# A change to a kernel

A Trainium2 kernel in Tile for eight cores. Each change is traced through the code before it is run; then its result is given, and at the end why.

## The inputs

From the reference program:

~~~python
D_MODEL = 1024
BATCH = 1
SEQ = 1024
DEPTH = 1
N_MEM = 256
RWKV_HEAD = 64
RWKV_WIDTH = D_MODEL
RWKV_HEADS = RWKV_WIDTH // RWKV_HEAD
DECAY_LORA = 64
AAA_LORA = 64
VRES_LORA = 32
RWKV_GN_EPS = 64e-5
CONV_WIDTH = D_MODEL
CONV_KERNEL = 31
LN_EPS = 1e-5
MEM_HEADS = 4
MEM_WIDTH = D_MODEL
MEM_HEAD_DIM = MEM_WIDTH // MEM_HEADS
N_BRANCH = 3
RMS_EPS = 1e-6
SHIFT_SIZES = (RWKV_WIDTH, RWKV_WIDTH, RWKV_WIDTH, DECAY_LORA, AAA_LORA)
REST_SIZES = (RWKV_WIDTH, 2 * CONV_WIDTH, CONV_WIDTH, MEM_WIDTH, MEM_WIDTH, N_BRANCH * D_MODEL)
RWKV_SHIFT = sum(SHIFT_SIZES)
N_IN = RWKV_SHIFT + sum(REST_SIZES)
kernel_name = "hybrid_rwkv7_conformer_memxattn_gated"
_first_inputs = setup_float32
_narrow_inputs = setup_float32
~~~

The reference program's inputs, by name, type and shape, before any split over the cores:

~~~text
x: bfloat16 [1, 1024, 1024]
mem: bfloat16 [1, 256, 1024]
g_norm: bfloat16 [1, 1024]
w_in: bfloat16 [1, 1024, 12416]
mu_shift: bfloat16 [1, 3200]
w0: bfloat16 [1, 1024]
w_decay_up: bfloat16 [1, 64, 1024]
a0: bfloat16 [1, 1024]
w_aaa_up: bfloat16 [1, 64, 1024]
k_k: bfloat16 [1, 1024]
k_a: bfloat16 [1, 1024]
r_k: bfloat16 [1, 16, 64]
gn_g: bfloat16 [1, 1024]
gn_b: bfloat16 [1, 1024]
w_proj_rwkv: bfloat16 [1, 1024, 1024]
w_vres_down: bfloat16 [0, 1024, 32]
mu_vres: bfloat16 [0, 32]
v0: bfloat16 [0, 1024]
w_vres_up: bfloat16 [0, 32, 1024]
b_glu: bfloat16 [1, 2048]
w_dw: bfloat16 [1, 31, 1024]
b_dw: bfloat16 [1, 1024]
ln_g: bfloat16 [1, 1024]
ln_b: bfloat16 [1, 1024]
w_proj_conv: bfloat16 [1, 1024, 1024]
b_proj_conv: bfloat16 [1, 1024]
g_mem_norm: bfloat16 [1, 1024]
w_mem_kv: bfloat16 [1, 1024, 2048]
w_proj_mem: bfloat16 [1, 1024, 1024]
w_out: bfloat16 [1, 1024, 1024]
g_final: bfloat16 [1024]
~~~

## The kernel

This version passes the check below. Parts that the changes do not touch are left out, as marked.

~~~python
import numpy as np
import ml_dtypes
import concourse.bass as bass
from concourse import mybir
BF = mybir.dt.bfloat16
F32 = mybir.dt.float32
I32 = mybir.dt.int32
ACTF = mybir.ActivationFunctionType
ALU = mybir.AluOpType
# ... lines 10 to 16 stand in the diff
    s["r_k"] = (None, C8, None)
    s["w_dw"] = (None, None, C8)
    s["w_decay_up"] = (None, None, C8)
    s["w_aaa_up"] = (None, None, C8)
    return s
def _constants():
    i = np.arange(128)
    p, t = i[:, None] % 64, np.arange(64)[None, :]
    cols = [np.eye(128)]
    cols += [-1.0 * (p < t), 1.0 * (p <= t)]
    cols += [1.0 * (p < t), 1.0 * (p <= t)]
    cols.append(1.0 * (p // 2 == t // 2))
    for b in (2, 4, 8, 16, 32):
        cols.append(1.0 * ((p // (2 * b) == t // (2 * b)) & (p // b != t // b)))
    cols += [1.0 * (p == t)] * 8
# ... lines 32 to 38 stand in the diff
    V, S, G, T, SP = nc.vector, nc.scalar, nc.gpsimd, nc.tensor, nc.sync
# ... lines 40 to 46 stand in the diff
        tc.tile_pool(name="wp", bufs=1) as PP,
        tc.tile_pool(name="tmp", bufs=2) as PT,
        tc.tile_pool(name="pmm", bufs=3, space=bass.MemoryType.PSUM) as PMM,
        tc.tile_pool(name="pwk", bufs=4, space=bass.MemoryType.PSUM) as PWK,
        tc.tile_pool(name="pst", bufs=1, space=bass.MemoryType.PSUM) as PST,
    ):
        def one(shape, dt, name):
            return P1.tile(shape, dt, name=name)
        PE_cm = tc.tile_pool(name="early", bufs=1)
        PE_ = PE_cm.__enter__()
        PA_cm = tc.tile_pool(name="earlya", bufs=1)
        PA = PA_cm.__enter__()
        def earlya(shape, dt, name):
            return PA.tile(shape, dt, name=name)
        def early(shape, dt, name):
            return PE_.tile(shape, dt, name=name)
        def f32t(name="f32"):
            return PT.tile([128, 520], F32, name=name, tag="f32", bufs=4)[:, 0:512]
        def bft(name="bft"):
            return PT.tile([128, 512], BF, name=name, tag="bft", bufs=4)
        def mm_ps(name="mm"):
            return PMM.tile([128, 512], F32, name=name, tag="mm")
        def wk_ps(name="wk"):
            return PWK.tile([128, 512], F32, name=name, tag="wk")
        def rsqrt(out, v, shape, tag, iters=2):
            t0 = PT.tile(shape, F32, name=f"nr{tag}")
            y = PT.tile(shape, F32, name=f"ny{tag}")
            V.tensor_scalar(t0[:].bitcast(I32), v.bitcast(I32), 1, None, op0=ALU.logical_shift_right)
            V.tensor_scalar(y[:].bitcast(I32), t0[:].bitcast(I32), -1.0, float(0x5F3759DF), op0=ALU.mult, op1=ALU.add)
            for it in range(iters):
                V.tensor_tensor(t0[:], y[:], y[:], op=ALU.mult)
                V.scalar_tensor_tensor(t0[:], t0[:], -0.5, v, op0=ALU.mult, op1=ALU.mult)
                V.scalar_tensor_tensor(out if it == iters - 1 else y[:], t0[:], 1.5, y[:], op0=ALU.add, op1=ALU.mult)
        cst = one([128, NCST], BF, "cst_sb")
        identt = one([128, 128], BF, "ident_sb")
        S.dma_start(out=identt[:], in_=cst_d[:, 0:128])
        ident = identt[:]
        mB = cst[:, 128:256]
        mK = cst[:, 256:384]
        m2 = cst[:, 384:448]
        moff = {b: cst[:, 448 + 64 * n:512 + 64 * n] for n, b in enumerate((2, 4, 8, 16, 32))}
        I8 = cst[:, 768:1280]
        blk64 = cst[:, 1280:1408]
        onesk = cst[:, 1408:1536]
# ... lines 91 to 103 stand in the diff
        def load_x(j):
            SP.dma_start(out=xall[:, j, :], in_=ins["x"][0, j * 128:(j + 1) * 128, :])
        w3 = ins["w_in"][0].rearrange("(k p) n -> p k n", p=128)
        def load_w(name, off, width=128, eng=SP, mult=128, idx=None):
            w = PW.tile([128, 8, width], BF, name=name, tag=f"w{width}", bufs=(6 if width == 128 else 2))
            eng.dma_start(out=w[:], in_=w3[:, :, bass.ds((pid if idx is None else idx) * mult + off, width)])
# ... lines 110 to 132 stand in the diff
        mTl = memx[:, 6144:8192].rearrange("p (a b) -> p a b", b=256)
        qT = memx[:, 4096:5120].rearrange("p (a b) -> p a b", b=512)
        qTl = memx[:, 5120:6144].rearrange("p (a b) -> p a b", b=512)
        pT = memx[:, 6144:7168].rearrange("p (a b) -> p a b", b=512)
# ... lines 137 to 163 stand in the diff
            row(10, ins["gn_b"][:, :])
            row(11, ins["b_glu"][0].rearrange("(s c) -> s c", s=2)[:, bass.ds(pid * 128, 128)])
            row(13, ins["b_dw"][:, :])
            row(22, ins["g_mem_norm"][0].rearrange("(k p) -> k p", p=128))
            row(30, ins["ln_g"][0].rearrange("(k p) -> k p", p=128))
            row(38, ins["ln_b"][0].rearrange("(k p) -> k p", p=128))
            for i in range(8):
                n = 4 if i < 7 else 3
                G.dma_start(out=vrC[4 * i:4 * i + 4, 0:32 * n].rearrange("g (j c) -> g j c", c=32),
                            in_=ins["w_dw"][0, 4 * i:4 * i + n, :].rearrange("j (g c) -> g j c", c=32))
            ps = PMM.tile([128, 48], BF, name="vps", tag="mm")
            T.transpose(ps[:], vrB[:], ident[0:48, 0:48])
            V.tensor_copy(vecB[:], ps[:])
            ps = PMM.tile([128, 32], BF, name="vps", tag="mm")
            T.transpose(ps[:], vrC[:], ident[0:32, 0:32])
            V.tensor_scalar(vecC[:], ps[:], 0.5, None, op0=ALU.mult)
            V.tensor_scalar(vxB[:, 9:11], vecB[:, 9:11], 0.5, None, op0=ALU.mult)
            V.tensor_scalar(vxB[:, 11:12], vecB[:, 12:13], 0.5, None, op0=ALU.mult)
            V.tensor_scalar(rkb[:], blk64, vcol(8), 0.5, op0=ALU.mult, op1=ALU.mult)
        hT = PP.tile([128, 8, 1024], BF, name="hT", tag="wpB")
# ... lines 184 to 213 stand in the diff
                V.scalar_tensor_tensor(dd[:, 1, :], ident, r1, dd[:, 0, :], op0=ALU.mult, op1=ALU.subtract)
                for q in range(2):
                    pt = PWK.tile([128, 4, 128], F32, name="xtp", tag="wk")
                    for k in range(4):
                        for z in range(2):
                            T.matmul(pt[:, k, :], xt[:, (q * 4 + k) * 128:(q * 4 + k + 1) * 128], dd[:, z, :], start=(z == 0), stop=(z == 1))
                    gb = vcol(gcol + 4 * q, 4).unsqueeze(2).to_broadcast([128, 4, 128])
                    mf = f32t("mf")
                    m3 = mf[:].rearrange("p (a b) -> p a b", a=4)
# ... lines 223 to 231 stand in the diff
                T.matmul(p[:], w[:, k, wsl], hT[:, k, half * 512:(half + 1) * 512], start=(k == 0), stop=(k == 7))
            return p
        full = slice(0, 128)
        sh = {}
        carry = {}
        def shifted(nm, w, half, mi):
            p = proj(w, full, half)
            if half == 0:
                sh[nm] = (early if nm == "v" else earlya)([128, 1024], BF, f"sh_{nm}")
                carry[nm] = one([128, 1], F32, f"cy_{nm}")
            o = sh[nm]
            q = f32t("shq")
            S.activation(q[:], p[:], ACTF.Copy, scale=vxc(mi))
            h0 = half * 512
            V.scalar_tensor_tensor(o[:, h0 + 1:h0 + 512], p[:, 0:511], vcol(mi), q[:, 1:512], op0=ALU.mult, op1=ALU.add)
# ... lines 247 to 249 left out
            else:
                V.scalar_tensor_tensor(o[:, h0:h0 + 1], carry[nm][:], vcol(mi), q[:, 0:1], op0=ALU.mult, op1=ALU.add)
        Pp = earlya([128, 16, 65], BF, "Pp")
        invP = earlya([128, 16, 64], BF, "invP")
        tha = {}
        emid = one([128, 16], F32, "emid")
        rho = one([128, 16], F32, "rho")
# ... lines 257 to 259 left out
        zer = early([128, 128], BF, "zer")
        V.memset(zer[:], 0.0)
        sps = PST.tile([128, 72], F32, name="sps", tag="st")
        def sep():
# ... lines 264 to 269 stand in the diff
            z = mm_ps()
            T.matmul(z[:], lora[0:64, :], tw[:], start=True, stop=True)
            th = f32t("thw")
            S.activation(th[:], z[:], ACTF.Tanh, bias=vxc(4), scale=0.5)
            z2 = mm_ps()
            T.matmul(z2[:], lora[64:128, :], sh["wa"][64:128, h0:h0 + 512], start=True, stop=True)
            tha[half] = f32t("tha")
            S.activation(tha[half][:], z2[:], ACTF.Tanh, bias=vxc(5), scale=0.5)
            V.tensor_scalar(th[:], th[:], -0.5 * EXPM05, -0.5 * EXPM05, op0=ALU.mult, op1=ALU.add)
            cum = f32t("cum")
            V.tensor_tensor_scan(cum[:], smask[:], th[:], 0.0, op0=ALU.mult, op1=ALU.add)
            cs = cum[:].rearrange("p (a b) -> p a b", b=64)
            mid = cs[:, :, 31:32]
            hh = slice(half * 8, half * 8 + 8)
            rel = PT.tile([128, 8, 65], F32, name="rel", tag="f32", bufs=4)
            V.tensor_tensor(rel[:, :, 1:65], cs, mid.to_broadcast([128, 8, 64]), op=ALU.subtract)
            V.tensor_scalar(rel[:, :, 0:1], mid, -1.0, None, op0=ALU.mult)
            S.activation(Pp[:, hh, :], rel[:], ACTF.Exp)
            S.activation(invP[:, hh, :], rel[:, :, 1:65], ACTF.Exp, scale=-1.0)
            S.activation(emid[:, hh].unsqueeze(2), mid, ACTF.Exp)
# ... lines 290 to 297 left out
        n2 = one([128, 16], F32, "n2")
        def b64(a):
            return a.rearrange("p (a b) -> p a b", b=64)
        def elementwise(half):
            hs = slice(half * 512, half * 512 + 512)
            ts = slice(half * 8, half * 8 + 8)
            r, k = sh["r"][:, hs], sh["k"][:, hs]
# ... lines 305 to 314 stand in the diff
            for h in range(2):
                sep()
                for j in range(8):
# ... lines 318 to 324 stand in the diff
            nn = PT.tile([128, 8], F32, name="nn", tag="nn")
            V.tensor_scalar(nn[:], sp[:], 1e-24, None, op0=ALU.max)
            V.reciprocal(n2[:, ts], nn[:])
            G.tensor_tensor(rk_p[:, hs], r, k2[:], op=ALU.mult)
        ABR = [early([128, 8, 2, 64], BF, f"ABR{a}") for a in range(2)]
        AKR = [early([128, 8, 2, 64], BF, f"AKR{a}") for a in range(2)]
        def a_mats(half, g):
# ... lines 332 to 344 left out
            V.tensor_tensor(AKR[half][:, g * 4:g * 4 + 4].rearrange("s j x t -> s j (x t)"), pk[:], mK.unsqueeze(1).to_broadcast([128, 4, 128]), op=ALU.mult)
        def time_major(half):
            ts = slice(half * 8, half * 8 + 8)
            pa = PWK.tile([128, 2, 8, 64], BF, name="tma", tag="wk")
            pb = PWK.tile([128, 2, 8, 64], BF, name="tmb", tag="wk")
            for h in range(2):
                sep()
                idq = ident[HS[h], 64 * h:64 * h + 64]
# ... lines 353 to 363 left out
            V.tensor_tensor(TMB[:, ts, :], pa[:, 1], n2[:, ts].unsqueeze(2).to_broadcast([128, 8, 64]), op=ALU.mult)
        WU = early([128, 16, 128], BF, "WU")
        GTd = early([128, 16, 128], BF, "GTd")
        G.memset(GTd[:], 0.0)
        PbL = {}
        for b in (2, 4, 8, 16, 32):
            PbL[b] = earlya([128, 512], BF, f"Pb{b}")
            G.tensor_copy(PbL[b][:], I8)
        Yf = {}
        def c8(a):
            return a.unsqueeze(1).to_broadcast([128, 8, 64])
        def inverse(half):
            ab = ABR[half][:, :, 0, :]
            L0 = PT.tile([128, 8, 64], BF, name="L0", tag="Lm", bufs=4)
# ... lines 378 to 381 left out
            def mk(b):
                Lb[b] = PT.tile([128, 8, 64], BF, name="Lb", tag="Lm", bufs=4)
                G.tensor_tensor(Lb[b][:], ab, c8(moff[b]), op=ALU.mult)
# ... lines 385 to 388 left out
            for h in range(2):
                sep()
                for j in range(8):
                    T.transpose(px[HS[h], j, :], Y[HS[h], j * 64:(j + 1) * 64], ident[HS[h], 64 * h:64 * h + 64])
            S.copy(X[:], px[:].rearrange("p a b -> p (a b)"))
            yield
            for b in (2, 4, 8, 16, 32):
# ... lines 396 to 421 left out
                yield
# ... lines 423 to 430 left out
        def solve(half):
            Y = Yf[half]
            pw = [PWK.tile([128, 4, 128], F32, name="pw", tag="wk") for _ in range(2)]
# ... lines 434 to 440 left out
        def chunk_mats(half):
            ts = slice(half * 8, half * 8 + 8)
# ... lines 443 to 445 left out
            T.matmul(pg[:].rearrange("p a b -> p (a b)"), ident, I8, start=True, stop=False, skip_group_check=True)
            for h in range(2):
                sep()
                for j in range(8):
                    J = half * 8 + j
                    T.matmul(pg[HS[h], j, :], WU[HS[h], J, 0:64], TMB[HS[h], J, :], start=False, stop=True, skip_group_check=True)
# ... lines 452 to 457 left out
            V.tensor_tensor(rho[:, half * 8:half * 8 + n].unsqueeze(2), Pp[:, half * 8:half * 8 + n, 64:65], emid[:, half * 8 + 1:half * 8 + n + 1].unsqueeze(2), op=ALU.mult)
            rD[half] = early([128, 8, 64], F32, f"rD{half}")
            V.tensor_tensor(rD[half][:, 0:n, :], pd[:, 0:n, :], rho[:, half * 8:half * 8 + n].unsqueeze(2).to_broadcast([128, n, 64]), op=ALU.mult)
            for h in range(2):
                S.copy(GTd[HS[h], ts, 64 * h:64 * h + 64], pg[HS[h]])
            V.tensor_tensor(AR[:, ts, 1, :], pq[:], AR[:, ts, 1, :], op=ALU.add)
        Sx = [one([128, 64], BF, f"Sx{j}") for j in range(16)]
        sdone = set()
        def state(J):
# ... lines 467 to 471 left out
            V.scalar_tensor_tensor(Sx[J + 1][:], sps[:, 0:64], rho[:, J:J + 1], d, op0=ALU.mult, op1=ALU.add)
        og = one([128, 8, 128], BF, "og")
        bon = rk_p
        rg = og[:].rearrange("p a b -> p (a b)")
        def output(half):
            po = PWK.tile([128, 8, 64], F32, name="po", tag="wk")
            T.matmul(po[:].rearrange("p a b -> p (a b)"), zer[:], I8, start=True, stop=False, skip_group_check=True)
            for h in range(2):
                sep()
                for j in range(8):
                    J = half * 8 + j
                    T.matmul(po[HS[h], j, :], ABR[half][HS[h], j, 1, :], WU[HS[h], J, 64:128], start=False, stop=False, skip_group_check=True)
                    T.matmul(po[HS[h], j, :], AKR[half][HS[h], j, 1, :], TMV[HS[h], J, :], start=False, stop=False, skip_group_check=True)
                    if J > 0:
                        T.matmul(po[HS[h], j, :], AR[HS[h], J, 1, :], Sx[J][HS[h], :], start=False, stop=(j == 7), skip_group_check=True)
            yield
            sq = f32t("gsq")
            S.activation(sq[:], po[:].rearrange("p a b -> p (a b)"), ACTF.Square)
            st = PT.tile([128, 2, 8], F32, name="gst", tag="gst")
            V.tensor_reduce(st[:, 0, :], po[:], axis=AX.X, op=ALU.add)
            V.tensor_reduce(st[:, 1, :], b64(sq[:]), axis=AX.X, op=ALU.add)
            V.tensor_scalar(st[:], st[:], 1.0 / 64, None, op0=ALU.mult)
            mv = PT.tile([128, 8], F32, name="gmv", tag="gmv")
            V.tensor_tensor(mv[:], st[:, 0, :], st[:, 0, :], op=ALU.mult)
            V.tensor_tensor(mv[:], st[:, 1, :], mv[:], op=ALU.subtract)
            V.tensor_scalar(mv[:], mv[:], 0.0, 64e-5, op0=ALU.max, op1=ALU.add)
            rr = PT.tile([128, 8], F32, name="grr", tag="grr")
            rsqrt(rr[:], mv[:], [128, 8], "g", iters=2)
# ... lines 500 to 507 stand in the diff
                for j in range(8):
                    T.transpose(pt[HS[h], j * 64:(j + 1) * 64], nb[HS[h], j * 64:(j + 1) * 64], ident[HS[h], 64 * h:64 * h + 64])
            ob = bft("gob")
            V.tensor_scalar(ob[:], pt[:], vxc(9), vxc(10), op0=ALU.mult, op1=ALU.add)
            hs = slice(half * 512, half * 512 + 512)
            V.tensor_tensor(ob[:], ob[:], bon[:, hs], op=ALU.add)
            V.tensor_tensor(og[:, half * 4:half * 4 + 4, :].rearrange("p a b -> p (a b)"), ob[:], rg[:, hs], op=ALU.mult)
        def bonus(half):
            hs = slice(half * 512, half * 512 + 512)
            p = mm_ps("bon")
            T.matmul(p[:], rkb[:], rk_p[:, hs], start=True, stop=True)
            V.tensor_tensor(bon[:, hs], p[:], sh["v"][:, hs], op=ALU.mult)
        def chain(half):
            shifted("wa", wwa, half, 3)
            decay(half)
            yield
            shifted("k", ww["k"], half, 1)
            yield
            shifted("r", ww["r"], half, 0)
            yield
            shifted("v", ww["v"], half, 2)
            yield
            elementwise(half)
            yield "ew"
            a_mats(half, 0)
            yield
            a_mats(half, 1)
            yield
            inv = inverse(half)
            next(inv)
            time_major(half)
            yield
            nx = 0
            for _ in inv:
# ... lines 542 to 544 left out
                yield
            solve(half)
            bonus(half)
            yield
            chunk_mats(half)
            yield "chunk"
            for J in range(half * 8, half * 8 + (8 if half == 0 else 7)):
                while J > 0 and J - 1 not in sdone:
                    yield
                state(J)
                sdone.add(J)
                yield
            while ("rg", half) not in flags:
                yield
            yield from output(half)
        sd_c = one([128, 8, 3, 128], BF, "sd_c")
        sd_m = one([128, 8, 3, 128], BF, "sd_m")
        rv_c = one([128, 8, 3, 128], BF, "rv_c")
        rv_m = one([128, 8, 3, 128], BF, "rv_m")
# ... lines 564 to 568 left out
        def load_wp(nm, pool, tag):
            wp[nm] = pool.tile([128, 8, 1024], BF, name=nm, tag=tag)
            SP.dma_start(out=wp[nm][:], in_=ins[nm][0].rearrange("(k p) n -> p k n", p=128))
# ... lines 572 to 575 left out
        def merge(w, half, dst):
            p = proj(w, full, half)
            th = f32t("thg")
            S.activation(th[:], p[:], ACTF.Tanh, scale=0.5)
            V.tensor_scalar(dst, ph4(th), 1.0, None, op0=ALU.add)
        def w1():
            return PW.tile([128, 8, 128], BF, name="act", tag="w128", bufs=6)
        def fill():
            wgb = load_w("wgb", 5248)
            wga = load_w("wga", 4224)
            wcg = load_w("wcg", 6272)
            wm1 = load_w("wmrg1", 9344 + 1024)
            cx = PP.tile([128, 8192], BF, name="cx", tag="wpA")
            up = cx[:, 0:1056]
            up4 = cx[:, 1056:1056 + 4208].rearrange("p (g t) -> p g t", g=4)
            dgs = cx[:, 5632:5632 + 1024].rearrange("p (a b) -> p a b", a=32)
            G.tensor_tensor(dgs, vecC[:].unsqueeze(2).to_broadcast([128, 32, 32]), sel32.unsqueeze(1).to_broadcast([128, 32, 32]), op=ALU.mult)
            G.memset(up[:, 0:30], 0.0)
            G.memset(up[:, 1054:1056], 0.0)
            for half in range(2):
                pg = proj(wgb, full, half)
                th = f32t("thg")
                S.activation(th[:], pg[:], ACTF.Tanh, bias=vxc(11), scale=0.5)
                V.tensor_scalar(th[:], th[:], 1.0, None, op0=ALU.add)
                yield
                pa = proj(wga, full, half)
                V.scalar_tensor_tensor(up[:, 30 + half * 512:30 + half * 512 + 512], pa[:], vcol(11), th[:], op0=ALU.add, op1=ALU.mult)
                yield
# ... lines 604 to 610 stand in the diff
                S.activation(th[:], p[:], ACTF.Tanh, scale=0.5)
                V.scalar_tensor_tensor(hv(sd_c, half, 1), ph4(th), 1.0, ph4(p), op0=ALU.add, op1=ALU.mult)
                yield
            for half in range(2):
                merge(wm1, half, hv(sd_c, half, 2))
                yield
            for half in range(2):
                pc = mm_ps("conv")
                for i in range(8):
                    for g in range(4):
                        T.matmul(pc[32 * g:32 * g + 32, :], dgs[:, i * 4 + g, :], up4[:, g, half * 512 + 4 * i:half * 512 + 4 * i + 512], start=(i == 0), stop=(i == 7), skip_group_check=True)
                S.activation(hv(sd_c, half, 0), ph4(pc), ACTF.Identity, bias=vcol(13))
                yield
            load_wp("w_proj_conv", PP, "wpA")
            a2a(rv_c[:].rearrange("p r b t -> p r (b t)"), sd_c[:].rearrange("p r b t -> p r (b t)"))
            hd = pid // 2
            par = pid % 2
            h4 = hT[:].rearrange("p k (j t) -> p (k j) t", t=128)
            G.tensor_copy(hq, h4[:, :, bass.ds(par * 64, 64)])
            hqm = hq.rearrange("p (k j) t -> p k (j t)", k=8)
            wkv = ins["w_mem_kv"][0].rearrange("(k p) n -> p k n", p=128)
            wmk = PW.tile([128, 8, 256], BF, name="wmk", tag="w256", bufs=2)
            SP.dma_start(out=wmk[:], in_=wkv[:, :, bass.ds(hd * 256, 256)])
            wmv = PW.tile([128, 8, 256], BF, name="wmv", tag="w256", bufs=2)
            SP.dma_start(out=wmv[:], in_=wkv[:, :, bass.ds(hd * 256 + 1024, 256)])
            kmT = one([128, 2, 256], BF, "kmT")
            vmm = one([128, 2, 256], BF, "vmm")
            pk = mm_ps("pk")
            for d in range(2):
                for k in range(8):
                    for z, mm_ in enumerate((mT, mTl)):
                        T.matmul(pk[:, d * 256:d * 256 + 256], wmk[:, k, d * 128:d * 128 + 128], mm_[:, k, :], start=(k == 0 and z == 0), stop=(k == 7 and z == 1))
            kmTl = one([128, 2, 256], BF, "kmTl")
# ... lines 644 to 649 stand in the diff
                for k in range(8):
                    T.matmul(pk[:, d * 256:d * 256 + 256], mT[:, k, d * 128:d * 128 + 128], wmv[:, k, :], start=(k == 0), stop=(k == 7))
            S.copy(vmm[:].rearrange("p a b -> p (a b)"), pk[:])
            yield
            wmg = load_w("wmg", 8320, width=256, mult=256, idx=hd)
            for d in range(2):
                p = mm_ps("pq")
# ... lines 657 to 660 left out
                yield
            def attn(j):
                p = mm_ps("psc")
                for d in range(2):
                    js = slice(j * 128, (j + 1) * 128)
# ... lines 666 to 668 left out
                mx = PT.tile([128, 1], F32, name="mx", tag="mx")
                V.tensor_reduce(mx[:], p[:, 0:256], axis=AX.X, op=ALU.max)
                V.tensor_scalar(mx[:], mx[:], -1.0 / 16, None, op0=ALU.mult)
                ex = PT.tile([128, 256], F32, name="ex", tag="ex")
                sm = PT.tile([128, 1], F32, name="sm", tag="sm")
                S.activation(ex[:], p[:, 0:256], ACTF.Exp, bias=mx[:], scale=1.0 / 16, accum_out=sm[:])
                V.reciprocal(sm[:], sm[:])
                pr = PT.tile([128, 256], BF, name="pr", tag="pr")
                V.tensor_scalar(pr[:], ex[:], sm[:], 0.5, op0=ALU.mult, op1=ALU.mult)
                return pr
            def attn2(j, pr):
                pt = PMM.tile([128, 2, 128], BF, name="ptp", tag="mm")
# ... lines 681 to 686 stand in the diff
            for d in range(2):
                p = mm_ps("pmg")
                for k in range(8):
                    T.matmul(p[:], wmg[:, k, d * 128:d * 128 + 128], hqm[:, k, :], start=(k == 0), stop=(k == 7))
                th = f32t("thg")
                S.activation(th[:], p[:], ACTF.Tanh, scale=0.5)
                sg = bft("sgm")
                V.scalar_tensor_tensor(sg[:], th[:], 1.0, p[:], op0=ALU.add, op1=ALU.mult)
                sgs.append(sg)
# ... lines 696 to 705 stand in the diff
                    prs = attn(3)
                yield
            for d in range(2):
                pa = mm_ps("patt")
                for m in range(2):
                    T.matmul(pa[:], vmm[:, m, d * 128:d * 128 + 128], pT[:, m, :], start=(m == 0), stop=(m == 1))
                V.tensor_tensor(sd_m[:, :, 0, d * 64:d * 64 + 64], pa[:].rearrange("p (j t) -> p j t", t=64), sgs[d][:].rearrange("p (j t) -> p j t", t=64), op=ALU.mult)
            load_wp("w_proj_mem", PP, "wpC")
# ... lines 714 to 737 stand in the diff
            for k in range(8):
                T.matmul(pvv[:, 0:128], onesk, dsq[:, k, :], start=(k == 0), stop=(k == 7))
            lv = PT.tile([128, 128], F32, name="lv", tag="ex")
            V.tensor_scalar(lv[:], pvv[:, 0:128], 1e-5, None, op0=ALU.add)
            lr = PT.tile([128, 128], F32, name="lr", tag="lr")
            rsqrt(lr[:], lv[:], [128, 128], "l", iters=2)
            lrb = PT.tile([128, 128], BF, name="lrb", tag="lrb")
# ... lines 745 to 788 stand in the diff
            for g in list(live):
                r = step(g)
                if r == "end":
                    live.remove(g)
                if g is c1 and r == "chunk":
                    PA_cm.__exit__(None, None, None)
# ... lines 795 to 809 stand in the diff
        xo = PW.tile([128, 1024], F32, name="xo", tag="w256", bufs=2)
        st = one([128, 4], F32, "fst")
        for n in range(2):
            p = mm_ps("pout")
            for o in range(8):
                T.matmul(p[:], yr[:, o, :], wp["w_out"][:, o, n * 512:(n + 1) * 512], start=(o == 0), stop=(o == 7))
            V.scalar_tensor_tensor(xo[:, n * 512:(n + 1) * 512], p[:], 0.5, xr[:, n * 512:(n + 1) * 512], op0=ALU.mult, op1=ALU.add)
            sq = bft("fsq")
            S.activation(sq[:], xo[:, n * 512:(n + 1) * 512], ACTF.Square, accum_out=st[:, n:n + 1])
        V.tensor_tensor(st[:, 2:3], st[:, 0:1], st[:, 1:2], op=ALU.add)
        V.tensor_scalar(st[:, 2:3], st[:, 2:3], 1.0 / 1024, 1e-6, op0=ALU.mult, op1=ALU.add)
        rsqrt(st[:, 3:4], st[:, 2:3], [128, 1], "f", iters=2)
        fo = PW.tile([128, 1024], BF, name="fo", tag="w128", bufs=6)
        V.scalar_tensor_tensor(fo[:], xo[:], st[:, 3:4], gfin[:], op0=ALU.mult, op1=ALU.mult)
        every = PP.tile([128, 8, 1024], BF, name="every", tag="wpA")
# ... lines 825 to 829 left out
        for q in range(2):
            (SP if q == 0 else S).dma_start(out=out3[:, q * 4:q * 4 + 4, :], in_=every[:, q * 4:q * 4 + 4, :])
        PL_cm.__exit__(None, None, None)
        PE_cm.__exit__(None, None, None)
~~~

## The check

Each version is built for the chip and then run in the instruction-level simulator with its race detector on. The run must end, and the outputs must be finite and agree with the reference within bounds. A version can fail by a data race, a semaphore race, a deadlock, NaN or inf, wrong values, a read of memory that it has not written, or a refusal by the build. The simulator fills memory that was never written with NaN and refuses most reads of bytes that still belong to an earlier tile. Tile gives a tile its slot at its first write; tiles of one tag take their slots in the order in which the code first writes them, while other ready work may be reordered; a deadlock over slots is found when the kernel is built. The race detector takes semaphore waits and drains, with what follows from them, as order. Queue order serves between TensorE's matmuls and transposes, except in the row-tile case below; on another engine it does not order a compute instruction's write after an earlier compute instruction's read, whatever the distance. It also counts as data races, when nothing orders them, two engines on one PSUM bank and 32-partition quadrant, reads included; two matmuls from different row tiles of one tiling mode into one bank and quadrant; and two Pool instructions in which different Q7 cores both read or both write the same 16 partitions, the cores being counted from each operand's start partition. A wait on an engine's compute instruction covers its earlier compute instructions. Most reads of SBUF or PSUM bytes last written under another tensor's name are refused, padding included.

## Change 1, to the kernel above

~~~diff
--- before.py
+++ after.py
@@ -10,7 +10,8 @@
 AX = mybir.AxisListType
 GROUP = [list(range(8))]
 C8 = ("core_a", "core_b", "hbm")
-INA = (0, 1, 2, 3, 4, 5, 6, 7, 8) + tuple(range(14, 22))
+INA = (0, 1, 2, 3) + tuple(range(14, 22))
+IND = (4, 5, 6, 7, 8)
 EXPM05 = float(np.exp(-0.5))
 def input_shard_spec():
     s = {k: (None, C8) for k in ("w0", "a0", "k_k", "k_a", "gn_g", "gn_b", "b_dw")}
@@ -32,7 +33,9 @@
     cols.append(1.0 * (i[:, None] // 64 == i[None, :] // 64))
     cols.append(np.full((128, 128), 1.0 / 1024))
     cols.append(np.ones((128, 128)))
+    late = 1.0 * (i[:, None] == np.arange(1024)[None, :] // 128)
     cols.append(1.0 * (i[:, None] % 32 == np.arange(32)[None, :]))
+    cols.append(late)
     return np.concatenate([np.asarray(c, np.float32) for c in cols], axis=1).astype(ml_dtypes.bfloat16)
 def kernel(tc, ins, outs):
     nc = tc.nc
@@ -40,7 +43,7 @@
     pid = nc.partition_id()
     cst_np = _constants()
     cst_d = nc.inline_tensor(cst_np, name="cst")
-    NCST = cst_np.shape[1]
+    NCST = cst_np.shape[1] - 1024
     with (
         tc.tile_pool(name="one", bufs=1) as P1,
         tc.tile_pool(name="win", bufs=6) as PW,
@@ -91,13 +94,15 @@
         ones1 = cst[:, 1536:1664]
         sel32 = cst[:, 1664:1696]
         vrA = one([32, 128], BF, "vrA")
+        vrD = one([32, 128], BF, "vrD")
         vrB = one([48, 128], BF, "vrB")
         vrC = one([32, 128], BF, "vrC")
         V.memset(vrA[:], 0.0)
+        V.memset(vrD[:], 0.0)
         V.memset(vrB[:], 0.0)
         V.memset(vrC[:], 0.0)
         def row(r, ap, eng=G):
-            vr = vrA if r in INA else vrB
+            vr = vrA if r in INA else (vrD if r in IND else vrB)
             eng.dma_start(out=vr[r:r + ap.shape[0], :], in_=ap)
         xall = PP.tile([128, 8, 1024], BF, name="xall", tag="wpA")
         x_t = [xall[:, j, :] for j in range(8)]
@@ -110,23 +115,28 @@
             return w
         row(14, ins["g_norm"][0].rearrange("(k p) -> k p", p=128), S)
         row(0, ins["mu_shift"][0, :3072].rearrange("(s c) -> s c", s=3)[:, bass.ds(pid * 128, 128)], S)
-        row(3, ins["mu_shift"][:, 3072:3200], S)
-        row(4, ins["w0"][:, :], S)
-        row(5, ins["a0"][:, :], S)
-        row(6, ins["k_k"][:, :], SP)
-        row(7, ins["k_a"][:, :], SP)
         row(8, ins["r_k"][0].rearrange("(o h) n -> o (h n)", o=1))
         for j in range(4):
             load_x(j)
-        SP.dma_start(out=cst[:], in_=cst_d[:, :])
+        row(3, ins["mu_shift"][:, 3072:3200], SP)
         wwa = PW.tile([128, 8, 128], BF, name="wwa", tag="w128")
         SP.dma_start(out=wwa[:], in_=w3[:, :, 3072:3200])
+        row(4, ins["w0"][:, :], SP)
+        row(5, ins["a0"][:, :], SP)
+        lora = one([128, 128], BF, "lora")
+        SP.dma_start(out=lora[0:64, :], in_=ins["w_decay_up"][0])
+        SP.dma_start(out=lora[64:128, :], in_=ins["w_aaa_up"][0])
         ww = {}
         ww["k"] = load_w("wk", 1024)
-        for j in range(4, 8):
+        row(6, ins["k_k"][:, :], SP)
+        row(7, ins["k_a"][:, :], SP)
+        for j in range(4, 6):
             load_x(j)
         ww["r"] = load_w("wr", 0)
+        for j in range(6, 8):
+            load_x(j)
         ww["v"] = load_w("wv", 2048)
+        SP.dma_start(out=cst[:], in_=cst_d[:, 0:NCST])
         memx = PP.tile([128, 8192], BF, name="memx", tag="wpC")
         hq = memx[:, 0:4096].rearrange("p (a b) -> p a b", b=64)
         mT = memx[:, 4096:6144].rearrange("p (a b) -> p a b", b=256)
@@ -137,27 +147,30 @@
         mem_t = [memx[:, i * 1024:(i + 1) * 1024] for i in range(2)]
         for i in range(2):
             SP.dma_start(out=mem_t[i], in_=ins["mem"][0, i * 128:(i + 1) * 128, :])
-        lora = one([128, 128], BF, "lora")
-        SP.dma_start(out=lora[0:64, :], in_=ins["w_decay_up"][0])
-        SP.dma_start(out=lora[64:128, :], in_=ins["w_aaa_up"][0])
         vecA = one([128, 32], F32, "vecA")
         vecB = one([128, 48], F32, "vecB")
         vecC = one([128, 32], F32, "vecC")
+        vecD = one([128, 32], F32, "vecD")
+        vxD = one([128, 16], F32, "vxD")
         vxA = one([128, 16], F32, "vxA")
         vxB = one([128, 16], F32, "vxB")
         def vcol(i, n=1):
-            return (vecA if i in INA else vecB)[:, i:i + n]
+            return (vecA if i in INA else (vecD if i in IND else vecB))[:, i:i + n]
         def vxc(i):
-            return (vxA if i < 9 else vxB)[:, i:i + 1]
+            return (vxA if i < 4 else (vxD if i < 9 else vxB))[:, i:i + 1]
         def vec_a():
             ps = PMM.tile([128, 32], BF, name="vps", tag="mm")
             T.transpose(ps[:], vrA[:], ident[0:32, 0:32])
             V.tensor_copy(vecA[:], ps[:])
             V.tensor_scalar(vxA[:, 0:4], vecA[:, 0:4], -1.0, 1.0, op0=ALU.mult, op1=ALU.add)
-            V.tensor_scalar(vxA[:, 4:6], vecA[:, 4:6], 0.5, None, op0=ALU.mult)
-            V.tensor_scalar(vxA[:, 6:7], vecA[:, 6:7], -1.0, None, op0=ALU.mult)
-            V.tensor_scalar(vxA[:, 7:8], vecA[:, 7:8], 0.5, None, op0=ALU.mult)
-            V.tensor_scalar(vxA[:, 8:9], vecA[:, 7:8], -0.5, 1.0, op0=ALU.mult, op1=ALU.add)
+        def vec_d():
+            ps = PMM.tile([128, 32], BF, name="vps", tag="mm")
+            T.transpose(ps[:], vrD[:], ident[0:32, 0:32])
+            V.tensor_copy(vecD[:], ps[:])
+            V.tensor_scalar(vxD[:, 4:6], vecD[:, 4:6], 0.5, None, op0=ALU.mult)
+            V.tensor_scalar(vxD[:, 6:7], vecD[:, 6:7], -1.0, None, op0=ALU.mult)
+            V.tensor_scalar(vxD[:, 7:8], vecD[:, 7:8], 0.5, None, op0=ALU.mult)
+            V.tensor_scalar(vxD[:, 8:9], vecD[:, 7:8], -0.5, 1.0, op0=ALU.mult, op1=ALU.add)
         rkb = one([128, 128], BF, "rkb")
         def vec_b():
             row(9, ins["gn_g"][:, :])
@@ -184,30 +197,33 @@
         ss = one([128, 10], F32, "ss")
         rs = one([128, 10], F32, "rs")
         vs = one([128, 10], F32, "vs")
-        def norm_group(tiles, c0, gcol, tag):
+        def norm_gen(tiles, c0, gcol, tag, late=False):
             n = len(tiles)
             for i, xt in enumerate(tiles):
-                sq = PT.tile([128, 1024], BF, name="sqx", tag=f"sq{i % 2}", bufs=1)
-                if i % 2 == 0:
+                sq = PT.tile([128, 1024], BF, name="sqx", tag=f"sq{i // 2 if late else i % 2}", bufs=1)
+                if (i % 2 == 0 and not late) or (late and i >= 2):
                     S.activation(sq[:], xt, ACTF.Square, accum_out=ss[:, c0 + i:c0 + i + 1])
                 else:
                     V.scalar_tensor_tensor(sq[:], xt, 1.0, xt, op0=ALU.mult, op1=ALU.mult, accum_out=ss[:, c0 + i:c0 + i + 1])
             V.tensor_scalar(vs[:, c0:c0 + n], ss[:, c0:c0 + n], 1.0 / 1024, 1e-6, op0=ALU.mult, op1=ALU.add)
             rsqrt(rs[:, c0:c0 + n], vs[:, c0:c0 + n], [128, n], tag, iters=2)
+            if gcol == 14:
+                for i, xt in enumerate(tiles):
+                    V.tensor_scalar(xt, xt, rs[:, c0 + i:c0 + i + 1], None, op0=ALU.mult)
+            yield
             for i, xt in enumerate(tiles):
                 r1 = rs[:, c0 + i:c0 + i + 1]
                 if gcol == 14:
-                    xs = PT.tile([128, 1024], BF, name="xs", tag="xb", bufs=2)
-                    V.tensor_scalar(xs[:], xt, r1, None, op0=ALU.mult)
                     pt = PWK.tile([128, 8, 128], BF, name="xtp", tag="wk")
                     for k in range(8):
-                        T.transpose(pt[:, k, :], xs[:, k * 128:(k + 1) * 128], ident)
+                        T.transpose(pt[:, k, :], xt[:, k * 128:(k + 1) * 128], ident)
                     o = hT[:, :, (c0 + i) * 128:(c0 + i) * 128 + 128]
                     if i % 2 == 0:
                         V.tensor_tensor(o, pt[:], vcol(gcol, 8).unsqueeze(2).to_broadcast([128, 8, 128]), op=ALU.mult)
                     else:
                         for k in range(8):
                             S.activation(o[:, k, :], pt[:, k, :], ACTF.Copy, scale=vcol(gcol + k))
+                    yield
                     continue
                 dd = PT.tile([128, 2, 128], BF, name="dd", tag="dd", bufs=2)
                 V.tensor_scalar(dd[:, 0, :], ident, r1, None, op0=ALU.mult)
@@ -223,9 +239,19 @@
                     V.tensor_tensor(m3, pt[:], gb, op=ALU.mult)
                     S.copy(mT[:, q * 4:q * 4 + 4, i * 128:i * 128 + 128], m3)
                     G.tensor_tensor(mTl[:, q * 4:q * 4 + 4, i * 128:i * 128 + 128], m3, mT[:, q * 4:q * 4 + 4, i * 128:i * 128 + 128], op=ALU.subtract)
+        wup = one([128, 512], BF, "wup")
+        V.memset(wup[:], 0.0)
+        def warm(n):
+            p = mm_ps("warm")
+            for _ in range(n):
+                T.matmul(p[:], wup[:, 0:128], wup[:], start=True, stop=True)
+        def norm_group(*a, **k):
+            for _ in norm_gen(*a, **k):
+                pass
+        warm(17)
         vec_a()
         norm_group(x_t[0:4], 0, 14, "a")
-        vec_b()
+        vec_d()
         def proj(w, wsl, half, out=None):
             p = out if out is not None else mm_ps()
             for k in range(8):
@@ -264,6 +290,8 @@
             T.matmul(sps[:, 64:72], zer[:], zer[:, 0:8], start=True, stop=True)
         HS = [slice(0, 64), slice(64, 128)]
         def decay(half):
+            if half == 0:
+                pass
             h0 = half * 512
             tw = PT.tile([64, 512], BF, name="tw", tag="tw", bufs=1)
             S.activation(tw[:], sh["wa"][0:64, h0:h0 + 512], ACTF.Tanh)
@@ -305,10 +333,10 @@
             kkn = bft("kkn")
             V.tensor_scalar(kkn[:], k, vxc(6), None, op0=ALU.mult)
             sq = bft("kksq")
-            V.tensor_tensor(sq[:], kkn[:], kkn[:], op=ALU.mult)
+            S.activation(sq[:], k, ACTF.Square, scale=vxc(6))
             V.tensor_tensor(AR[:, ts, 0, :], b64(kkn[:]), Pp[:, ts, 0:64], op=ALU.mult)
             aneg = bft("aneg")
-            V.tensor_scalar(aneg[:], tha[half][:], -0.5, -0.5, op0=ALU.mult, op1=ALU.add)
+            S.activation(aneg[:], tha[half][:], ACTF.Copy, bias=-0.5, scale=-0.5)
             V.tensor_tensor(aneg[:], aneg[:], kkn[:], op=ALU.mult)
             V.tensor_tensor(BT[:, ts, :], b64(aneg[:]), invP[:, ts, :], op=ALU.mult)
             sp = PWK.tile([128, 8], F32, name="ssq", tag="wk")
@@ -318,7 +346,7 @@
                     T.matmul(sp[HS[h], j:j + 1], sq[HS[h], j * 64:(j + 1) * 64], ones1[HS[h], 0:1], start=True, stop=True)
             V.tensor_tensor(AR[:, ts, 1, :], b64(r), Pp[:, ts, 1:65], op=ALU.mult)
             kf = bft("kf")
-            V.tensor_scalar(kf[:], tha[half][:], vxc(7), vxc(8), op0=ALU.mult, op1=ALU.add)
+            S.activation(kf[:], tha[half][:], ACTF.Identity, bias=vxc(8), scale=vxc(7))
             k2 = bft("k2")
             V.tensor_tensor(k2[:], k, kf[:], op=ALU.mult)
             V.tensor_tensor(KT[:, ts, :], b64(k2[:]), invP[:, ts, :], op=ALU.mult)
@@ -500,8 +528,8 @@
             nd_ = f32t("gnd")
             V.tensor_tensor(b64(nd_[:]), po[:], st[:, 0, :].unsqueeze(2).to_broadcast([128, 8, 64]), op=ALU.subtract)
             nb = bft("gnb")
-            yield
             V.tensor_tensor(b64(nb[:]), b64(nd_[:]), rr[:].unsqueeze(2).to_broadcast([128, 8, 64]), op=ALU.mult)
+            yield "stats"
             pt = PWK.tile([128, 512], BF, name="gtp", tag="wk")
             for h in range(2):
                 sep()
@@ -604,7 +632,7 @@
             for j in range(4):
                 for g in range(4):
                     (SP if g < 3 else G).dma_start(out=up4[32 * j:32 * j + 32, g, :], in_=up[32 * g:32 * g + 32, j:j + 1052])
-            norm_group(mem_t, 8, 22, "m")
+            yield from norm_gen(mem_t, 8, 22, "m")
             for half in range(2):
                 p = proj(wcg, full, half)
                 th = f32t("thg")
@@ -644,6 +672,7 @@
             S.copy(kmT[:].rearrange("p a b -> p (a b)"), pk[:])
             V.tensor_tensor(kmTl[:].rearrange("p a b -> p (a b)"), pk[:], kmT[:].rearrange("p a b -> p (a b)"), op=ALU.subtract)
             yield
+            wrg = load_w("wrg", 3200)
             wq = load_w("wq", 7296, width=256, mult=256, idx=hd)
             pk = mm_ps("pk")
             for d in range(2):
@@ -681,6 +710,14 @@
                 for d in range(2):
                     T.transpose(pt[:, d, :], pr[:, d * 128:(d + 1) * 128], ident)
                 V.tensor_copy(pT[:, :, j * 128:(j + 1) * 128], pt[:])
+            for half in range(2):
+                hs = slice(half * 512, half * 512 + 512)
+                p = proj(wrg, full, half)
+                th = f32t("thg")
+                S.activation(th[:], p[:], ACTF.Tanh, scale=0.5)
+                V.scalar_tensor_tensor(rg[:, hs], th[:], 1.0, p[:], op0=ALU.add, op1=ALU.mult)
+                flags.add(("rg", half))
+                yield
             prs = attn(0)
             yield
             sgs = []
@@ -696,10 +733,11 @@
                 attn2(d, prs)
                 prs = attn(d + 1)
                 yield
+            lng = ln()
             wm0 = load_w("wmrg0", 9344)
             wm2 = load_w("wmrg2", 9344 + 2048)
-            wrg = load_w("wrg", 3200)
             for half in range(2):
+                next(lng, None)
                 merge(wm2, half, hv(sd_m, half, 1))
                 attn2(2 + half, prs)
                 if half == 0:
@@ -714,24 +752,19 @@
             yield
             for half in range(2):
                 merge(wm0, half, hv(sd_m, half, 2))
-                yield
+                next(lng, None)
+                yield
+            load_wp("w_proj_rwkv", PP, "wpB")
             a2a(rv_m[:].rearrange("p r b t -> p r (b t)"), sd_m[:].rearrange("p r b t -> p r (b t)"))
-            for half in range(2):
-                hs = slice(half * 512, half * 512 + 512)
-                p = proj(wrg, full, half)
-                th = f32t("thg")
-                S.activation(th[:], p[:], ACTF.Tanh, scale=0.5)
-                V.scalar_tensor_tensor(rg[:, hs], th[:], 1.0, p[:], op0=ALU.add, op1=ALU.mult)
-                if half == 1:
-                    load_wp("w_proj_rwkv", PP, "wpB")
-                flags.add(("rg", half))
-                yield
+            for _ in lng:
+                yield
+        def ln():
             pm = mm_ps("lnm")
             for k in range(8):
                 T.matmul(pm[:, 0:128], onesk, rv_c[:, k, 0, :], start=(k == 0), stop=(k == 7))
-            dlt = w1()
+            dlt = PT.tile([128, 8, 128], BF, name="dlt", tag="xb", bufs=1)
             V.tensor_tensor(dlt[:], rv_c[:, :, 0, :], pm[:, 0:128].unsqueeze(1).to_broadcast([128, 8, 128]), op=ALU.subtract)
-            dsq = w1()
+            dsq = PT.tile([128, 8, 128], BF, name="dsq", tag="sq1", bufs=1)
             S.activation(dsq[:], dlt[:], ACTF.Square)
             yield
             pvv = mm_ps("lnv")
@@ -745,44 +778,53 @@
             V.tensor_copy(lrb[:], lr[:])
             V.tensor_tensor(dlt[:], dlt[:], lrb[:].unsqueeze(1).to_broadcast([128, 8, 128]), op=ALU.mult)
             yield
-            act_c = w1()
+            act_c = one([128, 8, 128], BF, "act_c")
             for k in range(8):
                 G.tensor_scalar(dlt[:, k, :], dlt[:, k, :], vcol(30 + k), vcol(38 + k), op0=ALU.mult, op1=ALU.add)
-            th = w1()
+            th = PT.tile([128, 8, 128], BF, name="lnth", tag="sq0", bufs=1)
             S.activation(th[:], dlt[:], ACTF.Tanh, scale=0.5)
             V.scalar_tensor_tensor(act_c[:], th[:], 1.0, dlt[:], op0=ALU.add, op1=ALU.mult)
             V.scalar_tensor_tensor(act_c[:], act_c[:], 0.25, rv_c[:, :, 1, :], op0=ALU.mult, op1=ALU.mult)
             yield
-            yield from branch(act_c, wp["w_proj_conv"], rv_c[:, :, 2, :], yacc, bias=True)
-            act_m = PW.tile([128, 4, 2, 2, 64], BF, name="act_m", tag="w128", bufs=6)
-            for th_ in range(2):
-                V.tensor_copy(act_m[:, :, :, th_, :], rv_m[:].rearrange("p (h q) b t -> p h q b t", q=2)[:, :, th_, 0, :].rearrange("p h (b t) -> p h b t", b=2))
-            ytmp = w1()
-            yield from branch(act_m[:].rearrange("p h b q t -> p (h b) (q t)"), wp["w_proj_mem"], rv_m[:, :, 1, :], ytmp)
-            V.tensor_tensor(yacc[:], yacc[:], ytmp[:], op=ALU.add)
+            acts.append(act_c)
+        acts = []
         flags = set()
         yacc = one([128, 8, 128], BF, "yacc")
         def branch(act, w, gate, dst, bias=False):
             for q in range(2):
                 p = mm_ps("ybr")
+                if bias:
+                    T.matmul(p[:], bp8[:], sel8[:, q * 512:q * 512 + 512], start=True, stop=False, skip_group_check=True)
                 for o in range(4):
                     oo = q * 4 + o
-                    pr_ = p[:, o * 128:(o + 1) * 128]
                     for k in range(8):
-                        T.matmul(pr_, w[:, k, oo * 128:(oo + 1) * 128], act[:, k, :], start=(k == 0), stop=(k == 7 and not bias))
-                    if bias:
-                        T.matmul(pr_, bpj[:, oo * 128:(oo + 1) * 128], ones1[0:1, :], start=False, stop=True)
+                        T.matmul(p[:, o * 128:(o + 1) * 128], w[:, k, oo * 128:(oo + 1) * 128], act[:, k, :], start=(k == 0 and not bias), stop=(k == 7), skip_group_check=bias)
                 V.tensor_tensor(dst[:, q * 4:q * 4 + 4, :], ph4(p), gate[:, q * 4:q * 4 + 4, :], op=ALU.mult)
                 yield
-        bpj = one([1, 1024], BF, "bpj")
-        SP.dma_start(out=bpj[:], in_=ins["b_proj_conv"][:, :])
+        bp8 = one([8, 128], BF, "bp8")
+        SP.dma_start(out=bp8[:], in_=ins["b_proj_conv"][0].rearrange("(k p) -> k p", p=128))
+        sel8 = one([8, 1024], BF, "sel8")
+        SP.dma_start(out=sel8[:], in_=cst_d[0:8, NCST:NCST + 1024])
         wp = {}
         c0, c1, fl = chain(0), chain(1), fill()
+        n2g = norm_gen(x_t[4:8], 4, 14, "c", late=True)
         def step(g):
             return next(g, "end")
-        while next(c0) != "ew":
+        step(n2g)
+        step(c0)
+        step(c0)
+        step(c0)
+        step(n2g)
+        step(c0)
+        step(fl)
+        step(n2g)
+        step(fl)
+        step(n2g)
+        step(c0)
+        step(n2g)
+        vec_b()
+        while step(n2g) != "end":
             pass
-        norm_group(x_t[4:8], 4, 14, "c")
         step(c1)
         live = [c0, fl, c1]
         while c1 in live:
@@ -795,15 +837,24 @@
                     PL_cm = tc.tile_pool(name="latea", bufs=1, reuse_waits="tile")
                     PL = PL_cm.__enter__()
                     load_wp("w_out", PL, "w_out")
+                if g is c1 and r == "stats":
+                    while fl in live:
+                        if step(fl) == "end":
+                            live.remove(fl)
+                    for _ in branch(acts[0], wp["w_proj_conv"], rv_c[:, :, 2, :], yacc, bias=True):
+                        pass
         rv_r = w1()
         gfin = PW.tile([128, 1024], BF, name="gfin", tag="w128", bufs=6)
         SP.dma_start(out=gfin[:], in_=ins["g_final"][:].partition_broadcast(128))
         xr = PW.tile([128, 1024], BF, name="xr", tag="w128", bufs=6)
         SP.dma_start(out=xr[:], in_=ins["x"][0][bass.ds(pid * 128, 128), :])
         a2a(rv_r[:], og[:])
-        while fl in live:
-            if step(fl) == "end":
-                live.remove(fl)
+        act_m = PW.tile([128, 4, 2, 2, 64], BF, name="act_m", tag="w128", bufs=6)
+        for th_ in range(2):
+            V.tensor_copy(act_m[:, :, :, th_, :], rv_m[:].rearrange("p (h q) b t -> p h q b t", q=2)[:, :, th_, 0, :].rearrange("p h (b t) -> p h b t", b=2))
+        ytmp = w1()
+        for q, _ in enumerate(branch(act_m[:].rearrange("p h b q t -> p (h b) (q t)"), wp["w_proj_mem"], rv_m[:, :, 1, :], ytmp)):
+            V.tensor_tensor(yacc[:, q * 4:q * 4 + 4, :], yacc[:, q * 4:q * 4 + 4, :], ytmp[:, q * 4:q * 4 + 4, :], op=ALU.add)
         yr = w1()
         for q, _ in enumerate(branch(rv_r, wp["w_proj_rwkv"], rv_m[:, :, 2, :], yr)):
             V.tensor_tensor(yr[:, q * 4:q * 4 + 4, :], yr[:, q * 4:q * 4 + 4, :], yacc[:, q * 4:q * 4 + 4, :], op=ALU.add)
~~~

### Trace

1. The hunks, in order.
 - INA shrinks to 0–3 and 14–21; IND takes 4–8.
 - `_constants` gains a 1024-column `late` block; NCST subtracts 1024.
 - New tile vrD [32,128]; `row` routes to three tiles.
 - Loads are reordered: lora moves up, cst becomes `cst_d[:, 0:NCST]`, and x loads are split 4–5 and 6–7.
 - vecD and vxD are added; `vec_a` is split into `vec_a` and `vec_d`.
 - `norm_group` becomes the generator `norm_gen`; x is scaled in place and tag xb leaves it.
 - `wup` and `warm(17)` are new; `vec_b` moves later.
 - Three elementwise ops move to ScalarE.
 - `output` yields "stats".
 - `wrg` load and rg projection move up in `fill`; LN becomes `ln()`, on tags xb, sq0, sq1.
 - `branch` takes its bias through bp8 and sel8.
 - The schedule is rewritten; branches move to the tail.

2. Constants. Before `late`, the columns are 128 + 128 + 128 + 64 + 5·64 + 512 + 128 + 128 + 128 + 32. The mask lines are `-1.0 * (p < t)` (64 wide), `1.0*(p<=t)` (64), two more of 64, then m2 64, moff 320, I8 512: 128+256+64+320+512 = 1280. Then blk64 to 1408, onesk to 1536, ones1 to 1664, sel32 to 1696. NCST = 1696, and `late` sits at 1696–2719. `cst_d[0:8, NCST:NCST+1024]` gives row k ones at columns 128k to 128k+127. The local name `late` in `_constants` is only an array. This closes.

3. Rows. vrA still gets rows 0–2, 3 and 14–21. Is row 8 (r_k) in IND? Yes, `vcol(8)` then reads vecD column 8. In `vec_b`, `rkb` uses `blk64`, from cst, loaded on SP, and `vcol(8)`, written by `vec_d`, which is called earlier in program order. vxc(0..3) reads vxA, 4–8 reads vxD, 9–11 vxB. vxD columns 4–8 are all written; columns 0–3 are not read. vecD is copied whole from a whole transpose of memset vrD. The order of memset before DMA is tracked. `row(14)` covers 14–21. This closes.

4. PSUM dtype and form in `vec_d`: a bf16 transpose of [32,128] to [128,32], the same form as `vec_a`. Even count 32, unit step: the Trainium skill's PSUM page states that such transposes land properly. This closes.

5. `warm(17)`: p is a PMM tile of [128,512] F32, one bank; wup is memset first. Seventeen matmuls each start=True. Nothing reads p, so release follows the last matmul. PMM bufs is 3, so the next tile takes another slot or waits. The PSUM pools total 3+4+1 = 8 banks. Is an output without a reader a fault? No line reads it, and no check named refuses it. This closes.

6. In-place scaling: `V.tensor_scalar(xt, xt, rs...)`. Same address, exact overlap, so nothing shifts between ports. Square ops on ACT read xt before; Tile tracks the write after read. xt belongs to xall, tag wpA, bufs=1, in PP. The next tile of that tag is `cx`, first written in `fill`. Does every xall read precede cx's first write in the code? Trace the driver: `step(n2g)` (stats and scaling), c0 three times, `step(n2g)` (tile 4), c0, `step(fl)`.

7. The first `step(fl)` runs the loads and then `cx = PP.tile(...)`, followed by `G.tensor_tensor(dgs, vecC...)`, which writes cx. At that point n2g has transposed only tile c0+i = 4; tiles 5, 6, 7 of xall are still read later by `T.transpose(pt[:, k, :], xt[...])` in the following `step(n2g)` calls. Question: is cx given xall's slot with xall still read later in program order?

8. The release of xall depends on all its accessors, which include the transposes traced later. The slot of cx waits for those transposes. Do these transposes wait for cx? The later transposes' operands are xt, ident and pt tiles of PWK. Tile's scheduling is a priority heap with slot allocation from the free pool, and "other ready work may be reordered", so a transpose later in code may go ahead of a blocked `dgs` op. G's queue may hold the blocked op, but transposes use T, V and S. So does a cycle arise through slots of the shared tags? Tiles of one tag are first written in code order.

9. Follow what lies in code between: first `step(fl)` continues from dgs through half 0: `pg = proj(wgb...)` takes a mm slot, `th = f32t("thg")` an f32 slot; tanh and add; yield. None needs cx. The second `step(fl)`, after tile 5, does `pa = proj(wga, full, half)` (mm slot) and `V.scalar_tensor_tensor(up[:, 30 + ...], pa[:], ..., th[:])`, which writes up in cx, blocked until xall is released. So pa (1 of 3 mm slots) and th (1 of 4 f32 slots) stay held until then. Next `step(n2g)` tile 6 (wk slot only), `step(c0)`, `step(n2g)` tile 7, `vec_b()`, then n2g end.

10. The step(c0) between tiles 6 and 7, if it is on the path to tile 7, must not wait on cx. Counting: three c0 before tile 4, the fourth before the first fl, the fifth between tiles 6 and 7. So the fifth is elementwise. It needs PWK `sp` (tag wk, slot order) and bft slots. Tile 7's pt comes after sp in tag wk order; must sp free or be written first? wk order: tile 4, 5, 6 pts, sp, tile 7 pt: bufs 4, the fifth needs one of the four free, and freeing tile 4's pt needs hT copying only. sp's first write is the matmul on sq and ones1; sq needs a bft slot and sh["k"]. Does anything there wait on cx?

11. f32 tag counting: order of f32 tiles is decay's th, tha, cum, rel, then shq for k, r, v, then thg (half 0, freed only when up is written), with tha[0] held until elementwise. Also q of wa before. Elementwise allocates no f32 in the printed lines. So holding thg and tha at once takes 2 of 4 slots. Decay: th, tha, cum, rel use 4 and release. No f32 tile is first written after thg before tile 7's chain. In n2g, `rsqrt` uses tags nr/ny with tag "c", no f32. mm: pg freed, pa held, `vec_b` takes two vps tiles: the first freed by copies, and 3 slots suffice. Elementwise's ssq does not use mm.

12. But vec_b matters: `dgs` reads `vecC`, and the write `V.tensor_scalar(vecC[:], ps[:], 0.5...)` stands in `vec_b()`. In the old order `vec_b()` ran before any chain. Now the first `step(fl)` traces `G.tensor_tensor(dgs, vecC[:]...)` before `vec_b()` is called. The call order is: fl at seventh position, fl again at ninth, `vec_b()` after the sixth `step(n2g)`. Tile records dependencies in trace order, so the dgs read has no earlier writer of vecC.

13. Is vecC written anywhere earlier? `vecC = one([128, 32], F32, "vecC")` only names it; pool `one` has bufs=1 and no memset. The only printed write is in `vec_b`. Likewise the first `step(fl)` reads `vxc(11)` (vxB, written in `vec_b`) as the tanh bias, and the second reads `vcol(11)` (vecB). So three reads are traced before their writes. Could fl's start be delayed? `fill` is a generator; its first `next` runs the body to the first yield, which follows `V.tensor_scalar(th[:], ..., 1.0...)`. The tanh line stands before it.

14. Recount the driver to be sure: n2g, c0, c0, c0, n2g, c0, fl, n2g, fl, n2g, c0, n2g, `vec_b()`. The decisive lines are printed. Does the generator object's closure defer values? `vxc(11)` evaluates `vxB[:, 11:12]` at that step; its bytes have no write then. The later write by vec_b becomes a write after read, and so comes after the tanh. Thus the read meets never-written bytes, or the builder refuses a read of a tile that has no slot, since the slot is given at first write.

15. Remaining places. `ln()` reuses sq0, sq1 and xb with lifetimes inside itself; n2g's writes of sq tiles ended long before. `branch` with bias: the seed matmul start=True over 512 columns, later start=False adds, K=8 rows at partition 0; correct. `ln` reads rv_c only after the a2a of conv in code order. `fl` is drained at "stats", so acts[0] exists. rg flags are set earlier than output needs them. aneg's Copy with immediate bias and kf's Identity are legal.

16. Forecast: the fault met first is the read of vxB, vecB and vecC before `vec_b()` writes them, certain on every schedule. It should show as a read of memory never written, rather than as NaN at an output, since the check refuses such reads.

Verdict before the run: it reads memory that it has not written, or goes out of bounds (chance of passing: 4 in 100).

### Result

The version read memory that it had not written, or went out of bounds.

~~~text
concourse.bass_interp.WorkerFailure: Worker process crashed during simulation: 1 (exit code 1), 2 (exit code 1), 3 (exit code 1), 4 (exit code 1), 5 (exit code 1), 6 (exit code 1), 7 (exit code 1), 8 (exit code 1)
Worker 1 raised RuntimeError: Attempt to read data for sbuf tensor vxB_177 (id: 25) accessed memory that's uninitialized
(The other workers' errors are in this exception's `raised`, and on stderr.)
~~~

## Trying a fix

Steps 12 and 13 found it. `vxB` in the message is the bias `vxc(11)` of `fill`'s first tanh, issued by `step(fl)` ahead of `vec_b()`, its only printed writer. Calling `vec_b()` before the first `step(fl)` also covers `vecC` in `dgs` and `vcol(11)` in `vecB`.

~~~diff
--- before.py
+++ after.py
@@ -817,4 +817,5 @@
         step(n2g)
         step(c0)
+        vec_b()
         step(fl)
         step(n2g)
@@ -823,5 +824,4 @@
         step(c0)
         step(n2g)
-        vec_b()
         while step(n2g) != "end":
             pass
~~~

With `vec_b()` traced first, `vecB`, `vecC` and `vxB` have writers before every read in `fill`, and `vecD` is already written for `rkb`. The two `vps` tiles now precede `pg` and `pa` in tag mm, and both are freed by copies, so no slot cycle appears. No space is added. The risk left is a fault in the new schedule, `ln` or the tail that this early stop hid. Chance of passing: 77 in 100.

The patched version passed the check.

The run confirms that the three early reads in `fill` were the whole failure and that nothing hidden behind them fails the check; the patched version was not run on a chip. The patch cures the fault. It gives up part of the later place of `vec_b()`, whose loads and transposes now come ahead of tiles 5 to 7. Holding both early `step(fl)` calls back until after `vec_b()` would be another place to mend, untested.

## Why change 1 failed

The deciding rule is that a read needs an earlier write, and Tile takes that order from the code as traced; a write traced later only waits for the read. The rule comes from the run's refusal and the order of the calls. In the kernel before the change, `vec_b()` stood right after the first `norm_group`, before any `step(fl)`. A chip would be harmed: its operands would be whatever bytes lay there (not run).

The trace in hindsight. The forecast was right. Steps 12 to 14 decided it, by setting `vec_b()` against the two `step(fl)` calls and naming three reads without a writer.

Steps 12, 9 and 11 slip. Step 12 puts "`vec_b()` after the sixth `step(n2g)`"; those calls stand at places 1, 5, 8, 10 and 12, so it follows the fifth, as step 14's list shows. Step 9 says "None needs cx" of what lies between `dgs` and the first yield, but it passes over the two `G.memset(up[:, ...` lines, which write `cx` too. Step 11 counts `tha` among the tiles that decay releases, though `tha[0]` is read in `elementwise` and held until then, as the same step says elsewhere. None of these changes the forecast.

The first result settles the open alternative of step 14, that the builder might refuse a tile without a slot: the build accepted it, and the simulator refused the read. The patched version keeps the order of the `step` calls and passes, which bears out the conclusion of steps 8 to 11: writing `cx` in the first `step(fl)`, with tiles 5 to 7 of `xall` still to be transposed, makes no deadlock. It also bears out step 15, which found no fault in `ln()`, the bias seed in `branch` and the drain at "stats".

To carry over. When a change moves a set-up call such as `vec_b()` later, or steps a generator earlier, list every tile that the call writes and check that each read of those tiles now traced ahead of it finds its bytes written by an earlier instruction.
